# Interleaving the two column pairs of the second-half down projection in the piece plan of both FFN layers

A Trainium2 kernel in raw Bass, reviewed for correctness before it was run.

## The reference

~~~python
import jax, jax.numpy as jnp
from jax import lax
import numpy as np
import math
D_MODEL = 2048
BATCH = 1
SEQ = 256
DEPTH = 1
CHUNK = 64
D_CONV = 1024
CONV_WIDTH = 31
N_HEADS = 16
HEAD_DIM = 64
D_ATTN = N_HEADS * HEAD_DIM
IDX_HEADS = 16
IDX_DIM = 64
TOPK_MAX = 256
Q_BLOCK = 128
N_BRANCH = 2
D_FF = -(-8 * D_MODEL // (3 * 256)) * 256
EPS = 1e-6
SZ_GLU = 2 * D_CONV
SZ_IQ = IDX_HEADS * IDX_DIM
SZ_GATE = N_BRANCH * D_MODEL
OFF_1 = SZ_GLU
OFF_2 = OFF_1 + D_ATTN
OFF_3 = OFF_2 + D_ATTN
OFF_4 = OFF_3 + D_ATTN
OFF_5 = OFF_4 + SZ_IQ
OFF_6 = OFF_5 + IDX_DIM
OFF_7 = OFF_6 + IDX_HEADS
D_IN = OFF_7 + SZ_GATE
def rms_norm(x, g):
    xf = x.astype(jnp.float32)
    y = xf * lax.rsqrt(jnp.mean(xf * xf, axis=-1, keepdims=True) + EPS)
    return (y * g.astype(jnp.float32)).astype(x.dtype)
def layer_norm(x, g, b):
    xf = x.astype(jnp.float32)
    mu = jnp.mean(xf, axis=-1, keepdims=True)
    var = jnp.mean(jnp.square(xf - mu), axis=-1, keepdims=True)
    y = (xf - mu) * lax.rsqrt(var + EPS)
    return (y * g.astype(jnp.float32) + b.astype(jnp.float32)).astype(x.dtype)
def conv_branch(u_glu, w_dw, b_dw, g_ln, b_ln, w_out):
    a, gt = jnp.split(u_glu, 2, axis=-1)
    u = a * jax.nn.sigmoid(gt)
    u = lax.conv_general_dilated(
        u, w_dw[:, None, :], window_strides=(1,),
        padding=[(CONV_WIDTH - 1, 0)],
        dimension_numbers=("NWC", "WIO", "NWC"),
        feature_group_count=D_CONV) + b_dw
    u = jax.nn.silu(layer_norm(u, g_ln, b_ln))
    return u @ w_out
def sparse_attn_branch(q, k, v, q_idx, k_idx, w_idx, w_out):
    B, S = q.shape[0], q.shape[1]
    topk = min(TOPK_MAX, S // 4)
    nblk = S // Q_BLOCK
    qb_all = q.reshape(B, nblk, Q_BLOCK, N_HEADS, HEAD_DIM).transpose(1, 0, 2, 3, 4)
    qi_all = q_idx.reshape(B, nblk, Q_BLOCK, IDX_HEADS, IDX_DIM).transpose(1, 0, 2, 3, 4)
    wi_all = w_idx.reshape(B, nblk, Q_BLOCK, IDX_HEADS).transpose(1, 0, 2, 3)
    k4 = k.reshape(B, S, N_HEADS, HEAD_DIM)
    v4 = v.reshape(B, S, N_HEADS, HEAD_DIM)
    k_idx_f = k_idx.astype(jnp.float32)
    key_chunk = jnp.arange(S) // CHUNK
    idx_scale = (IDX_DIM ** -0.5) * (IDX_HEADS ** -0.5)
    attn_scale = HEAD_DIM ** -0.5
    gather = jax.vmap(lambda t, i: t[i])
    def block(args):
        blk, qb, qib, wb = args
        pos = blk * Q_BLOCK + jnp.arange(Q_BLOCK)
        q_chunk = pos // CHUNK
        admissible = key_chunk[None, :] <= q_chunk[:, None]
        rel = jax.nn.relu(jnp.einsum("bqhd,bsd->bqhs", qib.astype(jnp.float32), k_idx_f))
        score = jnp.einsum("bqhs,bqh->bqs", rel, wb.astype(jnp.float32)) * idx_scale
        score = jnp.where(admissible[None], score, -jnp.inf)
        _, sel = lax.top_k(score, topk)
        valid = key_chunk[sel] <= q_chunk[None, :, None]
        k_sel = gather(k4, sel)
        v_sel = gather(v4, sel)
        logits = jnp.einsum("bqhd,bqkhd->bqhk", qb, k_sel).astype(jnp.float32) * attn_scale
        logits = jnp.where(valid[:, :, None, :], logits, -jnp.inf)
        p = jax.nn.softmax(logits, axis=-1).astype(v4.dtype)
        return jnp.einsum("bqhk,bqkhd->bqhd", p, v_sel)
    out = lax.map(block, (jnp.arange(nblk), qb_all, qi_all, wi_all))
    out = out.transpose(1, 0, 2, 3, 4).reshape(B, S, D_ATTN)
    return out @ w_out
def first_inputs(seed: int = 0) -> dict:
    key = jax.random.key(seed)
    ks = jax.random.split(key, 20)
    f32 = jnp.float32
    def nrm(k, shape, fan_in, gain=1.0):
        return jax.random.normal(k, shape, f32) * (gain * fan_in ** -0.5)
    def ones_noise(k, shape):
        return 1.0 + 0.05 * jax.random.normal(k, shape, f32)
    L = DEPTH
    return {
        "x": jax.random.normal(ks[0], (BATCH, SEQ, D_MODEL), f32),
        "c": jax.random.normal(ks[1], (BATCH, D_MODEL), f32),
        "w_ada": nrm(ks[2], (L, D_MODEL, 6 * D_MODEL), D_MODEL, 0.5),
        "b_ada": 0.02 * jax.random.normal(ks[3], (L, 6 * D_MODEL), f32),
        "g_pre_mix": ones_noise(ks[4], (L, D_MODEL)),
        "w_in": nrm(ks[5], (L, D_MODEL, D_IN), D_MODEL),
        "w_dw": nrm(ks[6], (L, CONV_WIDTH, D_CONV), CONV_WIDTH),
        "b_dw": 0.02 * jax.random.normal(ks[7], (L, D_CONV), f32),
        "g_conv_ln": ones_noise(ks[8], (L, D_CONV)),
        "b_conv_ln": 0.02 * jax.random.normal(ks[9], (L, D_CONV), f32),
        "w_conv_out": nrm(ks[10], (L, D_CONV, D_MODEL), D_CONV),
        "w_attn_out": nrm(ks[11], (L, D_ATTN, D_MODEL), D_ATTN),
        "w_o": nrm(ks[12], (L, D_MODEL, D_MODEL), D_MODEL),
        "g_post_mix": ones_noise(ks[13], (L, D_MODEL)),
        "g_pre_ffn": ones_noise(ks[14], (L, D_MODEL)),
        "w_gate": nrm(ks[15], (L, D_MODEL, D_FF), D_MODEL),
        "w_up": nrm(ks[16], (L, D_MODEL, D_FF), D_MODEL),
        "w_down": nrm(ks[17], (L, D_FF, D_MODEL), D_FF),
        "g_post_ffn": ones_noise(ks[18], (L, D_MODEL)),
    }
def first_block(x, c, w_ada, b_ada, g_pre_mix, w_in, w_dw, b_dw, g_conv_ln, b_conv_ln,
              w_conv_out, w_attn_out, w_o, g_post_mix, g_pre_ffn, w_gate, w_up, w_down,
              g_post_ffn):
    c_act = jax.nn.silu(c)
    for l in range(DEPTH):
        mod = c_act @ w_ada[l] + b_ada[l]
        sh1, sc1, gt1, sh2, sc2, gt2 = jnp.split(mod[:, None, :], 6, axis=-1)
        h = rms_norm(x, g_pre_mix[l]) * (1.0 + sc1) + sh1
        proj = h @ w_in[l]
        u_glu, q, k, v, qi, ki, wi, gates = jnp.split(
            proj, [OFF_1, OFF_2, OFF_3, OFF_4, OFF_5, OFF_6, OFF_7], axis=-1)
        y_conv = conv_branch(u_glu, w_dw[l], b_dw[l], g_conv_ln[l], b_conv_ln[l], w_conv_out[l])
        y_attn = sparse_attn_branch(q, k, v, qi, ki, wi, w_attn_out[l])
        g = jax.nn.sigmoid(gates.astype(jnp.float32)).astype(x.dtype)
        g_conv, g_attn = jnp.split(g, 2, axis=-1)
        mixed = (g_conv * y_conv + g_attn * y_attn) @ w_o[l]
        x = x + gt1 * rms_norm(mixed, g_post_mix[l])
        h = rms_norm(x, g_pre_ffn[l]) * (1.0 + sc2) + sh2
        f = (jax.nn.silu(h @ w_gate[l]) * (h @ w_up[l])) @ w_down[l]
        x = x + gt2 * rms_norm(f, g_post_ffn[l])
    return x
MIX_WIDTH = D_MODEL
ATTN_WIDTH = MIX_WIDTH // 2
CONV_WIDTH_2 = MIX_WIDTH - ATTN_WIDTH
N_HEADS_2 = 8
HEAD_DIM_2 = ATTN_WIDTH // N_HEADS_2
QK_DIM = HEAD_DIM_2 // 2
CONV_K = 3
D_FF_2 = ((8 * D_MODEL + 3 * 256 - 1) // (3 * 256)) * 256
N_BUCKETS = 32
MAX_DISTANCE = 128
NORM_EPS = 1e-6
SUBLN_EPS = 1e-5
IN_COLS = 3 * ATTN_WIDTH + 3 * CONV_WIDTH_2
def rms_norm_2(x, g, eps=NORM_EPS):
    xf = x.astype(jnp.float32)
    y = xf * lax.rsqrt(jnp.mean(xf * xf, axis=-1, keepdims=True) + eps)
    return (y * g.astype(jnp.float32)).astype(x.dtype)
def rel_bucket(dist):
    n = jnp.maximum(dist, 0)
    max_exact = N_BUCKETS // 2
    nf = jnp.maximum(n, max_exact).astype(jnp.float32)
    large = max_exact + (jnp.log(nf / max_exact) / math.log(MAX_DISTANCE / max_exact)
                         * (N_BUCKETS - max_exact)).astype(jnp.int32)
    large = jnp.minimum(large, N_BUCKETS - 1)
    return jnp.where(n < max_exact, n, large)
def diff_attention(q, k, v, lam, rel_bias):
    b, s = q.shape[0], q.shape[1]
    nb = s // Q_BLOCK
    scale = QK_DIM ** -0.5
    k_pos = jnp.arange(s, dtype=jnp.int32)
    q_blocks = q.reshape(b, nb, Q_BLOCK, N_HEADS_2, 2, QK_DIM).transpose(1, 0, 2, 3, 4, 5)
    starts = jnp.arange(nb, dtype=jnp.int32) * Q_BLOCK
    def block(args):
        q_blk, start = args
        q_pos = start + jnp.arange(Q_BLOCK, dtype=jnp.int32)
        dist = q_pos[:, None] - k_pos[None, :]
        bias = jnp.transpose(rel_bias[rel_bucket(dist)], (2, 0, 1)).astype(jnp.float32)
        logits = jnp.einsum('bqhcd,bkhcd->bhcqk', q_blk, k).astype(jnp.float32) * scale
        logits = logits + bias[None, :, None]
        logits = jnp.where(dist >= 0, logits, -jnp.inf)
        p = jax.nn.softmax(logits, axis=-1)
        w = (p[:, :, 0] - lam * p[:, :, 1]).astype(v.dtype)
        return jnp.einsum('bhqk,bkhe->bqhe', w, v)
    o = lax.map(block, (q_blocks, starts))
    return o.transpose(1, 0, 2, 3, 4).reshape(b, s, N_HEADS_2, HEAD_DIM_2)
def short_conv(h, w):
    return lax.conv_general_dilated(
        h, w[:, None, :].astype(h.dtype), window_strides=(1,),
        padding=[(CONV_K - 1, 0)], dimension_numbers=('NWC', 'WIO', 'NWC'),
        feature_group_count=h.shape[-1])
def second_inputs(seed: int = 0) -> dict:
    key = jax.random.key(seed)
    ks = jax.random.split(key, 20)
    f32 = jnp.float32
    nrm = lambda k, shape, s: jax.random.normal(k, shape, f32) * s
    gain = lambda k, shape: 1.0 + 0.05 * jax.random.normal(k, shape, f32)
    return {
        "x": jax.random.normal(ks[0], (BATCH, SEQ, D_MODEL), f32),
        "w_in": nrm(ks[1], (DEPTH, D_MODEL, IN_COLS), D_MODEL ** -0.5),
        "w_out": nrm(ks[2], (DEPTH, MIX_WIDTH, D_MODEL), MIX_WIDTH ** -0.5),
        "lambda_q1": nrm(ks[3], (DEPTH, QK_DIM), 0.1),
        "lambda_k1": nrm(ks[4], (DEPTH, QK_DIM), 0.1),
        "lambda_q2": nrm(ks[5], (DEPTH, QK_DIM), 0.1),
        "lambda_k2": nrm(ks[6], (DEPTH, QK_DIM), 0.1),
        "subln_gain": gain(ks[7], (DEPTH, HEAD_DIM_2)),
        "conv_w": nrm(ks[8], (DEPTH, CONV_K, CONV_WIDTH_2), CONV_K ** -0.5),
        "conv_norm_gain": gain(ks[9], (DEPTH, CONV_WIDTH_2)),
        "rel_bias": nrm(ks[10], (N_BUCKETS, N_HEADS_2), 0.5),
        "w_gate": nrm(ks[11], (DEPTH, D_MODEL, D_FF_2), D_MODEL ** -0.5),
        "w_up": nrm(ks[12], (DEPTH, D_MODEL, D_FF_2), D_MODEL ** -0.5),
        "w_down": nrm(ks[13], (DEPTH, D_FF_2, D_MODEL), D_FF_2 ** -0.5),
        "norm_mix_pre": gain(ks[14], (DEPTH, D_MODEL)),
        "norm_mix_post": gain(ks[15], (DEPTH, D_MODEL)),
        "norm_ffn_pre": gain(ks[16], (DEPTH, D_MODEL)),
        "norm_ffn_post": gain(ks[17], (DEPTH, D_MODEL)),
    }
def second_block(x, w_in, w_out, lambda_q1, lambda_k1, lambda_q2, lambda_k2, subln_gain,
              conv_w, conv_norm_gain, rel_bias, w_gate, w_up, w_down,
              norm_mix_pre, norm_mix_post, norm_ffn_pre, norm_ffn_post):
    b, s, _ = x.shape
    A, C = ATTN_WIDTH, CONV_WIDTH_2
    split_at = [A, 2 * A, 3 * A, 3 * A + C, 3 * A + 2 * C]
    for l in range(DEPTH):
        lambda_init = 0.8 - 0.6 * math.exp(-0.3 * l)
        hn = rms_norm_2(x, norm_mix_pre[l])
        proj = hn @ w_in[l]
        q, k, v, gate_b, gate_c, hc = jnp.split(proj, split_at, axis=-1)
        q = q.reshape(b, s, N_HEADS_2, 2, QK_DIM)
        k = k.reshape(b, s, N_HEADS_2, 2, QK_DIM)
        v = v.reshape(b, s, N_HEADS_2, HEAD_DIM_2)
        lam = (jnp.exp(jnp.sum(lambda_q1[l].astype(jnp.float32) * lambda_k1[l].astype(jnp.float32)))
               - jnp.exp(jnp.sum(lambda_q2[l].astype(jnp.float32) * lambda_k2[l].astype(jnp.float32)))
               + lambda_init)
        a = diff_attention(q, k, v, lam, rel_bias)
        a = rms_norm_2(a, subln_gain[l], SUBLN_EPS) * (1.0 - lambda_init)
        a = a.reshape(b, s, A)
        c = gate_b * short_conv(gate_c * hc, conv_w[l])
        c = rms_norm_2(c, conv_norm_gain[l])
        mix = jnp.concatenate([a, c], axis=-1) @ w_out[l]
        x = x + rms_norm_2(mix, norm_mix_post[l])
        hn = rms_norm_2(x, norm_ffn_pre[l])
        f = (jax.nn.silu(hn @ w_gate[l]) * (hn @ w_up[l])) @ w_down[l]
        x = x + rms_norm_2(f, norm_ffn_post[l])
    return x
def setup_inputs(seed=0):
    out = dict(first_inputs(seed))
    for name, value in second_inputs(seed + 1).items():
        if name != "x":
            out[name + "_2"] = value
    return out
def reference(
    x, c, w_ada, b_ada, g_pre_mix, w_in, w_dw, b_dw, g_conv_ln, b_conv_ln, w_conv_out,
    w_attn_out, w_o, g_post_mix, g_pre_ffn, w_gate, w_up, w_down, g_post_ffn, w_in_2, w_out_2,
    lambda_q1_2, lambda_k1_2, lambda_q2_2, lambda_k2_2, subln_gain_2, conv_w_2,
    conv_norm_gain_2, rel_bias_2, w_gate_2, w_up_2, w_down_2, norm_mix_pre_2, norm_mix_post_2,
    norm_ffn_pre_2, norm_ffn_post_2,
):
    x = first_block(
        x, c, w_ada, b_ada, g_pre_mix, w_in, w_dw, b_dw, g_conv_ln, b_conv_ln, w_conv_out,
        w_attn_out, w_o, g_post_mix, g_pre_ffn, w_gate, w_up, w_down, g_post_ffn,
    )
    return second_block(
        x, w_in_2, w_out_2, lambda_q1_2, lambda_k1_2, lambda_q2_2, lambda_k2_2, subln_gain_2,
        conv_w_2, conv_norm_gain_2, rel_bias_2, w_gate_2, w_up_2, w_down_2, norm_mix_pre_2,
        norm_mix_post_2, norm_ffn_pre_2, norm_ffn_post_2,
    )
_drawn_inputs = setup_inputs
def setup_inputs(seed=0):
    import zlib
    import numpy as np
    out = dict(_drawn_inputs(seed))
    spreads = {}
    factors = {'b_conv_ln': 5.285,
     'g_post_ffn': 2.715,
     'lambda_q2_2': 8.0,
     'lambda_k2_2': 8.0,
     'lambda_q1_2': 8.0,
     'lambda_k1_2': 8.0,
     'subln_gain_2': 2.93}
    for name, (base, spread) in spreads.items():
        noise = np.random.default_rng([zlib.crc32(name.encode()), seed]).standard_normal(out[name].shape)
        drawn = base * np.exp(spread * noise) if base else spread * noise
        out[name] = __import__('jax').numpy.asarray(drawn.astype(out[name].dtype))
    for name, factor in factors.items():
        out[name] = (out[name] * factor).astype(out[name].dtype)
    return out
~~~

## The kernel before

This version passed the check below.

Parts that the change does not touch are left out, as marked.

~~~python
import itertools
from collections import deque, namedtuple
import numpy as np
import concourse.bass as bass
from concourse import mybir
T = 256
D = 2048
KW = 31
FCUT = [(0, 24), (24, 20)]
NRAW = 4
ASIDE = {4: 0, 5: 1, 7: 2}
VEC1 = 112
NSPL = 4
AHEAD = 2
NAPART = 4
ACTK = 24
FIRST = [10, 11, 0, 2, 1, 3, 8, 4, 5, 6]
Unit = namedtuple("Unit", "kind src off kt n tag value")
Piece = namedtuple("Piece", "unit half kt n chunk ks form add")
Form = namedtuple("Form", "raw add side t left")
STAR = 1
DUOS = (0, 1)
R2 = range(2)
FORMS = {1: Form((0, 0), None, 1, 1, ("A", 0, 0)),
# ... lines 25 to 34 left out
DUO = ["g", 1, "g", 5, "g", 6, "g", 7, "g", "g", "u", 4, "u", 2, "u", 3, "u", "u", "u"]
HELD = {1: "s1", 5: "m5", 6: "s2", 7: "s3"}
AFTER = {6: "s1", 7: "s2", 3: "m5"}
# ... lines 38 to 53 left out
class Chunk:
    def __init__(self, kind, j, x, st, first, last, apart, by):
# ... lines 56 to 59 left out
        self.before = None
        self.duo = self.side = None
class Plan:
    def __init__(self):
        self.units, self.pieces, self.chunks = [], [], []
        self.ada_at, self.mark = {}, {}
        self.later, self.owed, self.turn = [], 0.0, 0
        self.ada_no = {}
        self.count = {"ACT": 0, "DVE": 0}
        self.last_of = {}
        self.stars, self.in_duo, self.first_unit = set(), set(), {}
    def ada(self, queue, n):
        for tag in [queue.pop(0) for _ in range(min(n, len(queue)))]:
            self.ada_no[tag] = len(self.ada_no) + 1
            self.ada_at.setdefault(len(self.pieces), []).append(len(self.units))
            self.units.append(Unit("ada", "w_ada", (tag[0] * 16 + tag[1]) * 128 * 2048, 4, 512, tag, self.ada_no[tag]))
    def chunk(self, kind, j, x, by, st=None, first=True, last=True, apart=False, evictions=2):
        if st is None:
            st = self.turn
            self.turn ^= 1
        ch = Chunk(kind, j, x, st, first, last, apart, by)
        ch.before = self.last_of.get(st) if first else None
        self.chunks.append(ch)
        if last:
            for _ in range(evictions):
                self.count[by] += 1
                ch.emptied.append(self.count[by])
            self.last_of[st] = ch
        return ch
    def mm(self, ch, src, off, kt, n, k0, share=0.0):
        for half in range(2):
            h = kt // 2
            ch.p1 = len(self.pieces)
            ch.p0 = ch.p1 if ch.p0 is None else ch.p0
            self.pieces.append(Piece(len(self.units), half, h, n, ch, range(k0 + half * h, k0 + half * h + h), None, None))
        self.units.append(Unit("mm", src, off, kt, n, None, None))
        self.owed += share
        if self.owed >= 1:
            self.owed -= 1
            self.ada(self.later, 1)
    def three(self, chs, src, blocks):
        order = [(ch, half) for half in range(2) for ch in chs]
        for i, c in enumerate(blocks):
            for half in range(2):
                ch, h = order[2 * i + half]
                ch.p1 = len(self.pieces)
                ch.p0 = ch.p1 if ch.p0 is None else ch.p0
                self.pieces.append(Piece(len(self.units), half, 2, 512, ch, range(2 * h, 2 * h + 2), None, None))
            self.units.append(Unit("mm", src, c * 4 * 128 * 2048, 4, 512, None, None))
            yield i
    def cols(self, ch, src, c, kgs, nkg, share=0.0):
        for i, g in enumerate(kgs):
            self.mm(ch, src, (c * nkg + g) * 128 * 2048, 4, 512, 4 * i, share)
    def two(self, chs, srcs, nkg):
        for g in range(nkg):
            for ch, (src, c) in zip(chs, srcs):
                self.mm(ch, src, (c * nkg + g) * 128 * 2048, 4, 512, 4 * g)
    def duo(self, chs, srcs, nkg, order, site):
        def unit(side, g):
            src, first = srcs[side]
            self.in_duo.add(len(self.units))
            self.units.append(Unit("mm", src, (first + g) * 128 * 2048, 4, 512, None, None))
            return len(self.units) - 1
        for side in R2:
            chs[side].duo, chs[side].side = site, side
        star = {}
        rest = [[(g, half) for g in range(nkg) if g != STAR for half in range(2)] for _ in range(2)]
        loaded = {}
        for what in order:
            if what in FORMS:
                f = FORMS[what]
                ch, (side, half) = chs[f.side], f.raw
                for a in sorted({side, *(a for a, _ in f.add or ())}):
                    if a not in star:
                        star[a] = unit(a, STAR)
                        self.stars.add(star[a])
                add = f.add and tuple((star[a], b) for a, b in f.add)
                pc = Piece(star[side], half, 2, 512, ch, range(4 * STAR + 2 * half, 4 * STAR + 2 * half + 2), what, add)
            else:
                side = "gu".index(what)
                ch = chs[side]
                g, half = rest[side].pop(0)
                if half == 0:
                    loaded[side] = unit(side, g)
                pc = Piece(loaded[side], half, 2, 512, ch, range(4 * g + 2 * half, 4 * g + 2 * half + 2), None, None)
            ch.p1 = len(self.pieces)
            ch.p0 = ch.p1 if ch.p0 is None else ch.p0
            self.pieces.append(pc)
        assert not rest[0] and not rest[1]
    def here(self, name):
        self.mark[name] = len(self.pieces)
def make_plan():
    p = Plan()
    early = [(w, c) for c in range(16) for w in (1, 0)]
    p.later += [(2, c) for c in range(16)]
    p.later += [(w, c) for w in (4, 3) for c in range(16)]
    p.ada(early, 4)
    three = [p.chunk("first0", 0, "h", "ACT", st=0, first=True, last=False)]
    three += [p.chunk("part", (0, n), "h", "ACT", st=3 if n % 2 else 1) for n in (1, 2)]
    for i in p.three(three, "w_in", FIRST[:3]):
        p.ada(early, 2)
    for j in range(4):
        for n, c in enumerate(FIRST):
            if (j, n) in [(0, 0), (0, 1), (0, 2)]:
                continue
            if n == 0:
                ch = p.chunk("first0", j, "h", "ACT", st=0, first=j == 0, last=j == 3)
            else:
                ch = p.chunk("part", (j, n), "h", "ACT" if j == 0 else "DVE", st=3 if n % 2 else 1)
            p.mm(ch, "w_in", (c * 4 + j) * 128 * 2048, 4, 512, 4 * j)
            p.ada(early if j < 3 else p.later, int(n < (8 if j else 9)))
    p.here("kiwi")
    p.ada(p.later, 1)
    p.mm(p.chunk("kiwi", 0, "h", "ACT", evictions=1), "w_kiwi", 0, 16, 80, 0)
    p.ada(p.later, 1)
    p.here("k1")
    k1 = p.chunk("k1", 0, "h", "ACT")
    for g in range(4):
        p.mm(k1, "w_in", (7 * 4 + g) * 128 * 2048, 4, 512, 4 * g)
        p.ada(p.later, int(g == 0))
    p.cols(p.chunk("v1", 0, "h", "ACT"), "w_in", 9, range(4), 4)
    p.here("ga")
    p.owed -= 1.5
    for j in range(4):
        p.cols(p.chunk("ga", j, "h", "ACT"), "w_in", 16 + j, range(4), 4, 0.5)
    p.here("gc")
    for j in range(4):
        p.cols(p.chunk("gc", j, "h", "ACT"), "w_in", 12 + j, range(4), 4, 0.65)
    p.here("attn")
    for j in range(4):
        p.cols(p.chunk("attn", j, "at", "DVE"), "w_attn_out", j, range(2), 2, 0.75)
    p.here("conv")
    for j in range(4):
        p.cols(p.chunk("conv", j, "ct", "DVE"), "w_conv_out", j, range(2), 2, 0.5)
    p.here("wo")
    for j in range(4):
        p.cols(p.chunk("wo", j, "mix", "DVE", apart=j == 3), "w_o", j, range(4), 4, 0.7)
    assert not p.later
    p.later += [(5, c) for c in range(16)]
    plan_ffn(p, 0, "")
    assert not p.later
    p.here("in2")
    p.first_unit["in2"] = len(p.units)
    p.two([p.chunk("q2", j, "g0", "ACT") for j in range(2)], [("w_in_2", j) for j in range(2)], 4)
    for j in range(2):
        p.cols(p.chunk("k2", j, "g0", "ACT"), "w_in_2", 2 + j, range(4), 4)
    for j in range(2):
        p.cols(p.chunk("v2", j, "g0", "ACT"), "w_in_2", 4 + j, range(4), 4)
    p.here("conv2")
    for j in range(2):
        p.cols(p.chunk("gatec2", j, "g0", "ACT"), "w_in_2", 8 + j, range(4), 4)
        p.cols(p.chunk("hc2", j, "g0", "DVE"), "w_in_2", 10 + j, range(4), 4)
        p.cols(p.chunk("gateb2", j, "g0", "ACT"), "w_in_2", 6 + j, range(4), 4)
    p.here("out2")
    for c in (0, 2):
        two = []
        for d in range(2):
            two.append(p.chunk("out2a", c + d, "at2", None, last=False))
            p.cols(two[d], "w_out_2", c + d, range(2), 4)
        for d in range(2):
            ch = p.chunk("out2c", c + d, "ct2", "DVE", st=two[d].st, first=False, apart=c + d == 3)
            p.cols(ch, "w_out_2", c + d, range(2, 4), 4)
    plan_ffn(p, 1, "_2")
    p.here("end")
    return p
def plan_ffn(p, layer, ext):
    for part, (f0, fn) in enumerate(FCUT):
        p.here(f"ffn{layer}{part}")
        for c in range(fn // 4):
            if c == int(layer == 0 and part == 0):
                p.first_unit[f"ffn{layer}{part}"] = len(p.units)
            if part == 0 and c == 0:
                chs = [p.chunk("gate", (layer, 0, 0), f"f{layer}", "ACT"), p.chunk("up", (layer, 0, 0), f"f{layer}", "DVE")]
                p.two(chs, [("w_gate" + ext, 0), ("w_up" + ext, 0)], 4)
                p.owed = 0.0
                continue
            if layer in DUOS:
                st = 2 * ((c + part * (layer == 0)) % 2)
                chs = [p.chunk(kind, (layer, part, c), f"f{layer}", "DVE", st=st + i) for i, kind in enumerate(("gate", "up"))]
                p.duo(chs, [("w_gate" + ext, f0 + 4 * c), ("w_up" + ext, f0 + 4 * c)], 4, DUO, ("f", layer))
                continue
            ch = p.chunk("gate", (layer, part, c), f"f{layer}", "ACT")
            p.cols(ch, "w_gate" + ext, f0 // 4 + c, range(4), 4)
            ch = p.chunk("up", (layer, part, c), f"f{layer}", "DVE")
            p.cols(ch, "w_up" + ext, f0 // 4 + c, range(4), 4, 0.25)
        p.here(f"down{layer}{part}")
        p.first_unit[f"down{layer}{part}"] = len(p.units)
        for j in range(4):
            order = {(1, 0, 0): DOWN0, (0, 1, 0): DOWN3, (1, 1, 0): DOWN3, (1, 0, 2): DOWN1, (0, 1, 2): DOWN2, (1, 1, 2): DOWN2}.get((layer, part, j // 2 * 2))
            if order:
                if j % 2 == 0:
                    chs = [p.chunk("down", (layer, part, j + i), f"a{layer}{part}", "DVE", apart=part == 1 and j + i == 3,
                                   st=j + i if part == 0 else 2 + i if layer and j == 0 else None) for i in range(2)]
                    p.duo(chs, [("w_down" + ext, (j + i) * 11 + f0 // 4) for i in range(2)], fn // 4, order, ("d", layer, part))
                continue
            ch = p.chunk("down", (layer, part, j), f"a{layer}{part}", "DVE" if part else "ACT", apart=part == 1 and j == 3,
                         st=2 + j if layer and part else None)
            p.cols(ch, "w_down" + ext, j, range(f0 // 4, (f0 + fn) // 4), 11, 0.67)
class Steps:
    def __init__(self, nc, name, steps):
        self.sem = nc.alloc_semaphore(name)
        self.value = {s: i + 1 for i, s in enumerate(steps)}
        self.n = 0
    def __call__(self, *step):
        return self.sem, self.value[step if len(step) > 1 else step[0]]
    def one(self, *step):
        self.n += 1
        assert self(*step)[1] == self.n, (step, self.n)
        return self.sem, 1
class Waits:
    def __init__(self, engine):
        self.engine, self.passed = engine, {}
    def wait_ge(self, sem, value):
        if self.passed.get(sem.name, 0) < value:
            self.passed[sem.name] = value
            self.engine.wait_ge(sem, value)
class Lane:
    def __init__(self):
        self.jobs, self.n = [], 0
    def begin(self, slot, job):
        self.n += 1
        self.jobs.append([slot, self.n, job])
    def slot(self, s):
        for job in sorted(j for j in self.jobs if j[0] <= s):
            try:
                while job[0] <= s:
                    job[0] = s + next(job[2])
            except StopIteration:
                self.jobs.remove(job)
def build(nc, A):
    f32 = mybir.dt.float32
    f32r = mybir.dt.float32r
    ALU = mybir.AluOpType
    ACT = mybir.ActivationFunctionType
    AX = mybir.AxisListType
    NEG = -1.0e30
    OUTSIDE = -3.0e38
    TAKEN = -3.4e38
    EPS = 1e-6
    LAM0 = 0.8 - 0.6 * float(np.exp(-0.3 * 0))
    P = make_plan()
    M = P.mark
    NP = len(P.pieces)
    def sb(name, shape, dt=f32):
        return nc.alloc_sbuf_tensor(name, [128] + shape, dt)
    X = sb("X", [2, D])
    raw = [sb(f"raw{i}", [4, 512]) for i in range(NRAW)]
    whi = [sb(f"whi{i}", [1024], f32r) for i in range(NSPL)]
    wlo = [sb(f"wlo{i}", [1024], f32r) for i in range(NSPL)]
# ... lines 309 to 312 left out
    GT = sb("GT", [D])
# ... lines 314 to 316 left out
    VECS = sb("VECS", [nv])
    GTC = sb("GTC", [2, 16])
# ... lines 319 to 321 left out
    MA = sb("MA", [2, 16])
    MB = sb("MB", [2, 16])
    STT = sb("STT", [256])
    LC = sb("LC", [8])
    LS = sb("LS", [16])
    SUMS = sb("SUMS", [60])
    WI = sb("WI", [2, 16])
# ... lines 329 to 336 left out
    SS = [at(f"SS{i}", 16384 + 4096 * i, [4, 256]) for i in range(2)]
    VV = at("VV", 24576, [2, 1024])
    GC = at("GC", 16384, [2, D])
# ... lines 340 to 346 left out
    SC = at("SC", 67584, [2, T])
    MK = at("MK", 69632, [2, T])
    RB = at("RB", 41984, [8])
    RD = at("RD", 50176, [384])
    O2 = at("O2", 66560, [2, 1024])
    aside = [at(f"aside{i}", o, [4, 512]) for i, o in enumerate([50176, 58368, 66560])]
    OH = at("OH", 36864, [384])
    PR = [PR0, at("PR1", 71680, [4, T])]
    LAMJ = at("LAMJ", 36864 + 1536, [128])
    CROW = at("CROW", 0, [D])
    LAMV = at("LAMV", 36864 + 2048, [256])
    PART = [at(f"PART{i}", o, [2, 512]) for i, o in enumerate([32768, 0, 4096, 8192, 12288, 46080])]
    rel = [at(f"rel{i}", 75776 + 4096 * i, [2, 512]) for i in range(2)]
    stg = [at(f"stg{i}", 75776 + 2048 * i, [512]) for i in range(6)]
    SG = at("SG", 75776, [2, 512])
    FT = at("FT", 75776 + 4096, [4, T])
# ... lines 363 to 366 left out
    FO = at("FO", 50176, [2, D])
    FO2 = at("FO2", 16384, [2, D])
    GPB = at("GPB", 66560, [D])
    SNP = at("SNP", 66560, [4, 512])
    SH = nc.alloc_sbuf_tensor_at("SH", [128, 4, T], f32r, offset=pr_at)
    S32 = at("S32", 66560 + 4096, [4, T])
    SL = at("SL", 75776 + 2048 * 4, [4, T], f32r)
# ... lines 374 to 381 left out
    BT = at("BT", 41984, [8, 256])
    CB = GT
    raw += [GT[:, :].rearrange("p (a b) -> p a b", a=4), at("rawa", 50176, [4, 512]), at("rawb", 58368, [4, 512]),
            at("rawc", 40960, [4, 512])]
    LENT = [(4, "down01", "in2"), (4, "ffn10", None), (5, "ffn00", "down00"), (6, "ffn00", "down00"), (7, "ffn01", "down01")]
    cv2 = GT[:, :].rearrange("p (c t) -> p c t", c=8)
    MIX = X
    RR = SUMS[:, 56:60]
    GROW = at("GROW", 75776 + 2048 * 6, [128])
    assert P0 + 75776 + 2048 * 6 + 512 <= nc.sbuf_usable_end
    bank = [nc.alloc_psum_tensor(f"bank{i}", [128, 512], f32) for i in range(6)]
    both = nc.alloc_psum_tensor("bank67", [128, 2, 512], f32)
# ... lines 394 to 416 left out
    def tk(t):
        return slice(t * 128, t * 128 + 128)
    def pair(ap, c):
        return ap[:, c:c + 2, :].rearrange("p a b -> p (a b)")
    S = nc.alloc_semaphore
# ... lines 422 to 431 left out
    R = range
    pro_pool = steps("pro_pool", ["zero", "ident"])
    HG = [range(0, 2), range(2, 4), range(4, 8), range(8, 12), range(12, 16)]
# ... lines 435 to 450 left out
    TJ = [(n, t) for n in ("qi0", "qi4", "u0", "u4", "q0", "q4", "k0") for t in R(2)] + ["ki", ("k4", 0), ("k4", 1)]
# ... lines 452 to 463 left out
    TAPS = [(j, hf) for j in R(KW) for hf in R(2)]
    ON_ACT = [j % 4 != 3 for j in R(KW)]
# ... lines 466 to 478 left out
    QT = [(q, t) for q in R(4) for t in R(2)]
    TQ = [(q, t) for t in R(2) for q in R(4)]
    JT = QT
# ... lines 482 to 508 left out
    SITES = [("f", 0), ("f", 1), ("d", 0, 1), ("d", 1, 0), ("d", 1, 1)]
    s_act = {i: steps("s_act_" + "".join(map(str, i)), ["hi"]) for i in SITES}
    s_dve = {i: steps("s_dve_" + "".join(map(str, i)), [*("abcdefghij" if i[0] == "f" else ""), "lo"]) for i in SITES}
    s_pool = {i: steps("s_pool_" + "".join(map(str, i)), list("abcdefghij")) for i in SITES if i[0] == "d"}
    held = {i: steps("held_" + "".join(map(str, i)), [(pc.chunk.j, HELD[pc.form]) for pc in P.pieces
                                                      if pc.chunk.duo == i and pc.form in HELD]) for i in SITES}
    def held_of(ch, name):
        return held[ch.duo](ch.j, name)
    def twin(ch):
        return chunk_of("gate" if ch.kind == "up" else "up", ch.j) if ch.duo[0] == "f" else chunk_of(
            "down", (*ch.j[:2], ch.j[2] ^ 1))
    def held_in(ch, t):
        name = ("s1", "s3", "s2", "m5")[t + 2 * ch.side]
        return held[ch.duo]((ch if ch.side else twin(ch)).j, name)
    silu = {n: steps(f"silu{n}", [(p, c, t) for p, c in d_items for t in R(2)]) for n in DUOS}
    upm = {n: steps(f"upm{n}", [(p, c, t) for p, c in d_items for t in R(2)]) for n in DUOS}
# ... lines 525 to 547 left out
    def chunk_of(kind, j):
        return next(ch for ch in P.chunks if ch.kind == kind and ch.j == j and ch.last)
    def empty(kind, j, t):
        ch = chunk_of(kind, j)
# ... lines 552 to 590 left out
    def raw_of(unit, half):
        return flat(unit)[:, half * 1024:half * 1024 + 1024]
    adds = [p for p in range(NP) if P.pieces[p].add]
    add_no = {p: i + 1 for i, p in enumerate(adds)}
    closing = {}
    for p in range(NP):
        pc = P.pieces[p]
        for t in range(2):
            if pc.form is None or FORMS[pc.form].t == t:
                closing[(pc.chunk, t)] = p
    def piece_aps(p):
        pc = P.pieces[p]
        n = pc.kt * pc.n
        return flat(pc.unit)[:, pc.half * n:pc.half * n + n], high_of(p)[:, 0:n], low_of(p)[:, 0:n]
    b2a = next(ch for ch in reversed(P.chunks) if ch.kind == "out2a")
    homes = []
    for b, oh, ol, read in ((M["ffn00"], 0, 24576, M["wo"]), (M["in2"], 0, 24576, aparts[1].p1 - 3), (M["ffn10"], 50176, 58368, b2a.p1 + 1)):
# ... lines 608 to 614 left out
    XS = {"h": (HTh, HTl), "g0": (HTh, HTl), "f0": (HTh, HTl), "f1": (HTh, HTl), "mix": (HTh, HTl), "at": (ATh, ATl),
          "at2": (ATh, ATl), "ct": (CTh, CTl), "ct2": (CTh, CTl), "a00": (ACTh, ACTl[0]), "a01": (ACTh, ACTl[1]),
          "a10": (ACTh, ACTl[0]), "a11": (ACTh, ACTl[1])}
    def wait_hi(w, x, k, t):
# ... lines 619 to 625 left out
        elif x == "mix":
            w.wait_ge(*mt_act(k // 4, 1))
        elif x == "f0" and k < 4:
            w.wait_ge(*q0_dve[0]("hi", k // 2 * 2, t))
        elif x in ("g0", "f1") and k < 4:
            w.wait_ge(*q0_act[1 if x == "g0" else 2](k, t))
        elif x == "f0":
            w.wait_ge(*part_act[0](k))
        elif x == "g0":
# ... lines 635 to 644 left out
    def wait_lo(w, x, k, t):
# ... lines 646 to 652 left out
        elif x == "mix":
            w.wait_ge(*mt_dve(k // 4, 1))
        elif x == "f0" and k < 4:
            w.wait_ge(*q0_dve[0]("lo", t))
        elif x in ("g0", "f1") and k < 4:
            w.wait_ge(*q0_dve[1 if x == "g0" else 2]("lo", k, t))
        elif x == "f0":
            w.wait_ge(*m_dve("lo", k // 2 * 2))
        elif x == "g0":
# ... lines 662 to 671 left out
    TJ_SRC = {"qi0": (stg[4], stg[5]), "k4": (stg[4], stg[5]), "qi4": (PART[0][:, 0, :], PART[0][:, 1, :]),
# ... lines 673 to 683 left out
    TJ_SLOT = [63, 64, 65, 66, 71, 72, 75, 76, 77, 78, 79, 80, 81, 82, 83, 91, 92]
# ... lines 685 to 690 left out
    WIDE = M["kiwi"]
    JOIN = AHEAD + 2
    GT_SLOT = [M["conv"] + 6, M["down01"] + 1]
# ... lines 694 to 753 left out
    for p in R(NP):
        for unit in [P.pieces[p].unit, *(a for a, _ in P.pieces[p].add or ())]:
            final_piece[unit] = p
    def arrived(w, i):
        w.wait_ge(*landing(i))
    def ahead(s):
        return [p for p in (s + AHEAD, s + AHEAD + 1) if p < NP and (p == s + AHEAD and s <= WIDE or p > s + AHEAD and s >= WIDE)]
    def in_order(s):
        ch = P.pieces[s].chunk
        return not (s in starts or s - 1 in starts or ch.kind == "kiwi" or ch.apart and s > ch.p1 - NAPART)
    uses = list(itertools.accumulate(int(in_order(s)) for s in R(NP)))
    def tensor(e):
# ... lines 766 to 771 left out
        def piece(s):
# ... lines 773 to 775 left out
            if s - 1 in starts:
                return
            pc = P.pieces[s]
            ch = pc.chunk
            hi, lo = high_of(s), low_of(s)
# ... lines 781 to 806 left out
            if pc.form:
                form(s)
                return
            if ch.duo and ch.side:
                for name in ("m5", "s3"):
                    w.wait_ge(*held_of(ch, name))
# ... lines 813 to 815 left out
        def form(s):
            pc = P.pieces[s]
            ch, f = pc.chunk, FORMS[pc.form]
            hi, lo = high_of(s), low_of(s)
            o = bank[2 * ch.st + f.t][:, :]
            if pc.form in AFTER:
                w.wait_ge(*held_of(ch, AFTER[pc.form]))
            if f.left[0] == "S":
                w.wait_ge(*s_act[ch.duo]("hi"))
                w.wait_ge(*s_dve[ch.duo]("lo"))
                left = [[x[:, f.left[1], j * 128:j * 128 + 128] for j in R(2)] for x in (SHs[ch.duo], SLs[ch.duo])]
            else:
                for k in pc.ks:
                    wait_hi(w, ch.x, k, f.left[1])
                    wait_lo(w, ch.x, k, f.left[1])
                left = [[x[:, k, tk(f.left[1])] for k in R(4 * STAR + 2 * f.left[2], 4 * STAR + 2 * f.left[2] + 2)]
                        for x in XS[ch.x]]
            for ps in R(3):
                if ps == 2:
                    w.wait_ge(lo_done, s + 1)
                for j in R(2):
                    i = e.matmul(o, left[ps == 1][j], (lo if ps == 2 else hi)[:, j * 512:j * 512 + 512],
                                 start=pc.form in (1, 5) and ps == 0 and j == 0,
                                 stop=(pc.form in HELD or closing[(ch, f.t)] == s) and ps == 2 and j == 1,
# ... lines 840 to 847 left out
        def one_pass(s, ps, *ts):
            pc = P.pieces[s]
            ch = pc.chunk
            hi, lo = high_of(s), low_of(s)
            xh, xl = XS[ch.x]
            w.wait_ge(hi_done, s + 1)
            for j, t in [(j, t) for j in R(pc.kt) for t in ts]:
# ... lines 855 to 861 left out
                i = e.matmul(bank[2 * ch.st + t][:, :], (xl if ps == 1 else xh)[:, k, tk(t)],
                             (lo if ps == 2 else hi)[:, j * 512:j * 512 + 512],
                             start=ch.first and ps == 0 and s == ch.p0 and j == 0,
                             stop=ch.last and ps == 2 and s == closing[(ch, t)] and j == pc.kt - 1,
                             skip_group_check=bool(ch.duo and ch.side))
            return i
        def first_quarter(n, t):
# ... lines 869 to 884 left out
        def begin(n):
            a = (B0, B1, B2)[n]
            b = a + 1
            ch = P.pieces[a].chunk
            first_quarter(n, 0)
            w.wait_ge(emptied[ch.before.by], ch.before.emptied[-1])
# ... lines 891 to 1160 left out
    def scalar(e):
# ... lines 1162 to 1165 left out
        def split(p):
            src, hi, lo = piece_aps(p)
            arrived(w, P.pieces[p].unit)
            if p in add_no:
                w.wait_ge(add_done, add_no[p])
# ... lines 1171 to 1181 left out
        def evict(ch, ts=R(2)):
            for t in ts:
                B = bank[2 * ch.st + t]
# ... lines 1185 to 1214 left out
                elif ch.kind in ("wo", "out2c"):
# ... lines 1216 to 1228 left out
                    square(stg[i % 6][:, :], B[:, :], SUMS[:, 8 * n + 4 * t + ch.j:8 * n + 4 * t + ch.j + 1]).then_inc(
                        *sq_act[n].one(ch.j, t))
                elif ch.kind == "gate" and not ch.duo:
                    n, part, c = ch.j
                    w.wait_ge(*summed(ch, t))
# ... lines 1234 to 1236 left out
                    e.activation(SG[:, t, :], B[:, :], ACT.Silu,
                                 scale=RR[:, 2 + t:3 + t] if n else 1.0).then_inc(emptied["ACT"], 1)
                elif ch.kind == "down" and ch.j[1] == 0 and not ch.duo:
                    n, _, j = ch.j
                    w.wait_ge(*summed(ch, t))
# ... lines 1242 to 1270 left out
        def hold(p):
            pc = P.pieces[p]
            ch = pc.chunk
            name = HELD[pc.form]
            if ch.duo[-1] == 1 and ch.duo[0] == "d":
                return
            i = ("s1", "s3", "s2", "m5").index(name)
            w.wait_ge(pe_done, p + 1)
            if ch.duo[0] == "d":
                w.wait_ge(*res_dve[2](3, 1))
                dst = FO[:, i % 2, cs(ch.j[2] - 1 + i // 2)]
            else:
# ... lines 1283 to 1289 left out
                dst = SNP[:, i, :]
            copy(dst, bank[2 * ch.st + FORMS[pc.form].t][:, :]).then_inc(*held[ch.duo].one(ch.j, name))
        def gates(n, part, c):
            for t in R(2):
# ... lines 1294 to 1299 left out
            yield 1
        def forms_high(site):
            w.wait_ge(*(s_dve if site[0] == "f" else s_pool)[site]("j"))
            copy(SHs[site][:, :, :], S32s[site][:, :, :]).then_inc(*s_act[site].one("hi"))
            yield 1
        def gate_free(n, part, c):
# ... lines 1306 to 1477 left out
        def xt_copy(c):
            w.wait_ge(*xt_pe(c))
            copy(pair(xT, c), bank[4 + c // 2 % 2][:, :]).then_inc(*xt_act.one(c))
        def xts(*blocks):
            for c in blocks:
# ... lines 1483 to 1625 left out
        def conv2_act():
# ... lines 1627 to 1631 left out
            for c in R(0, 8, 2):
                w.wait_ge(*c2_dve("norm", c + 1))
                copy(pair(CTh, c), cv2[:, c:c + 2, :].rearrange("p a b -> p (a b)")).then_inc(*c2_act.one("hi", c))
            yield 1
        e.dma_start(CROW[0:1, :], A["c"]).then_inc(c_in, 16)
# ... lines 1637 to 1640 left out
        for _ in sqrt_table():
            pass
        w.wait_ge(*pro_dve("sq1"))
        e.activation(rr1, ss1, ACT.Sqrt, bias=eps1, scale=1.0 / D).then_inc(*pro_act.one("root"))
# ... lines 1645 to 1652 left out
        for _ in first_h(0):
            pass
        split(1)
        for c in (4, 6):
# ... lines 1657 to 1705 left out
        for s in R(NP + 1):
            if s == 2:
                for _ in first_h(1):
                    pass
            if s + 1 in starts:
                boundary(starts[s + 1], s)
# ... lines 1712 to 1714 left out
            elif s < WIDE:
                for p in ahead(s):
                    split(p)
            if s - 1 in ends and s - 1 not in last_of:
                evict(ends[s - 1])
            if s and s - 1 < NP and P.pieces[s - 1].form in HELD:
                hold(s - 1)
            lane.slot(s)
            if s >= WIDE:
                for p in ahead(s):
                    split(p)
    def vector(e):
        w = Waits(e)
        lane = Lane()
        M_, A_, S_ = ALU.mult, ALU.add, ALU.subtract
# ... lines 1730 to 1739 left out
        def ada(i):
            which, c = P.units[i].tag
            layer = which // 3
            out = (MB, MA, GTC)[which % 3][:, layer, c:c + 1]
            src = flat(i)
            arrived(w, i)
# ... lines 1746 to 1804 left out
        def evict(ch, ts=R(2)):
            for t in ts:
                B = bank[2 * ch.st + t][:, :]
# ... lines 1808 to 1825 left out
                elif ch.kind in ("wo", "out2c") and ch.j < 3:
                    times_row(final[ch.kind], ch.j, t, B)
                elif ch.kind in ("gate", "up") and ch.duo:
                    n, part, c = ch.j
                    i = t + 2 * (ch.kind == "up")
# ... lines 1831 to 1833 left out
                elif ch.kind == "up":
# ... lines 1835 to 1843 left out
                    m.then_inc(emptied["DVE"], 1)
                elif ch.kind == "down" and (ch.j[1] or ch.duo):
                    n, part, j = ch.j
                    w.wait_ge(*summed(ch, t))
                    if part:
                        w.wait_ge(*empty("down", (n, 0, j), t))
                    if ch.duo:
                        w.wait_ge(*held_in(ch, t))
                    e.tensor_tensor(FO[:, t, cs(j)], B, FO[:, t, cs(j)], A_).then_inc(emptied["DVE"], 1)
                elif ch.kind == "hc2":
                    w.wait_ge(*summed(ch, t))
                    w.wait_ge(*empty("gatec2", ch.j, t))
                    stt(stg[2 + t][:, :], B, RR[:, t:t + 1], stg[2 + t][:, :], M_, M_).then_inc(emptied["DVE"], 1)
            if ch.kind == "up" and ch.duo:
                n, part, c = ch.j
                for t in R(2):
# ... lines 1860 to 2079 left out
        def boundary(n, s):
# ... lines 2081 to 2116 left out
            else:
                rest(n, 1, 0, 1, 2, 3)
        def low_sums(site):
            w.wait_ge(*s_act[site]("hi"))
            e.tensor_tensor(SLs[site][:, :, :], S32s[site][:, :, :], r32(SHs[site][:, :, :]), S_).then_inc(*s_dve[site].one("lo"))
            yield 1
        def take(p):
            pc = P.pieces[p]
            ch = pc.chunk
            if ch.duo[0] != "d" or ch.duo[2] != 1:
                return
            name = HELD[pc.form]
# ... lines 2129 to 2132 left out
            e.tensor_tensor(FO[:, t, cs(j)], bank[2 * ch.st + FORMS[pc.form].t][:, :], FO[:, t, cs(j)], A_).then_inc(
                *held[ch.duo].one(ch.j, name))
        def forms_left(site):
            n = site[1]
            q = 4 * STAR
            xh, xl = XS["f%d" % n]
            (h00, l00), (h01, l01), (h10, l10), (h11, l11) = [
                [r32(x[:, q + 2 * h:q + 2 * h + 2, tk(t)]) for x in (xh, xl)] for t in R(2) for h in R(2)]
            s1, s2, s3, s4 = [tri(S32s[site][:, i, :], 2) for i in R(4)]
            d = s_dve[site]
            w.wait_ge(*res_dve[2 * n](3, 1))
            w.wait_ge(*rows_of(2 * n, 3, 1))
            w.wait_ge(*(g_dve[2](7) if n else m_dve("lo", 6)))
            w.wait_ge(*part_act[2 * n](7))
            for name, out, a, b, op, after in (
# ... lines 2148 to 2154 left out
                if name in "bdfhj":
                    yield 1
            w.wait_ge(*s_act[site]("hi"))
            w.wait_ge(*res_act[2](3, 1) if n else part_act[0](15))
            e.tensor_tensor(SLs[site][:, :, :], S32s[site][:, :, :], r32(SHs[site][:, :, :]), S_).then_inc(*d.one("lo"))
            yield 1
        def join(p):
            (ua, ha), (ub, hb) = P.pieces[p].add
            dst = raw_of(P.pieces[p].unit, P.pieces[p].half)
            arrived(w, ua)
            arrived(w, ub)
# ... lines 2166 to 2168 left out
        def pieces_ahead(s):
            for p in ahead(s):
                if s >= 0:
                    for i in P.ada_at.get(p, ()):
                        ada(i)
                    if s == 2:
                        for _ in first_h(1):
                            pass
                        low(3)
                if s != 1:
                    low(p)
        def norm_modulated():
# ... lines 2181 to 2183 left out
            for q in R(1, 4):
                bs = part_banks(q)
                for i, c in enumerate(R(4 * q, 4 * q + 4, 2)):
# ... lines 2187 to 2197 left out
                    w.wait_ge(*m_dve("full", c + 1))
                    e.tensor_tensor(pair(HTl, c), sg[:, :], r32(pair(HTh, c)), S_).then_inc(*m_dve.one("lo", c))
                if q < 3:
                    for t in R(2):
# ... lines 2202 to 2342 left out
        def conv2():
# ... lines 2344 to 2352 left out
            for c in R(0, 8, 2):
                w.wait_ge(*c2_act("hi", c))
                e.tensor_tensor(pair(CTl, c), cv2[:, c:c + 2, :].rearrange("p a b -> p (a b)"), r32(pair(CTh, c)),
                                S_).then_inc(*c2_dve.one("lo", c))
            yield 1
# ... lines 2358 to 2368 left out
        for _ in first_h(0):
            pass
        for j, s in enumerate((17, 37, 57)):
            lane.begin(s, first_h(j + 2))
# ... lines 2373 to 2415 left out
        for s in R(-AHEAD, NP + 1):
# ... lines 2417 to 2425 left out
            if s - 1 in ends and s - 1 not in last_of and ends[s - 1].kind != "part":
                evict(ends[s - 1])
            if 0 < s <= NP and P.pieces[s - 1].form in HELD:
                take(s - 1)
            if s >= 0:
# ... lines 2431 to 2437 left out
    def gpsimd(e):
        w = Waits(e)
        plus, minus = ALU.add, ALU.subtract
        def forms_left(n, part):
            site, q = ("d", n, part), 4 * STAR
            xh, xl = XS["a%d%d" % (n, part)]
            (h00, l00), (h01, l01), (h10, l10), (h11, l11) = [
                [r32(x[:, q + 2 * h:q + 2 * h + 2, tk(t)]) for x in (xh, xl)] for t in R(2) for h in R(2)]
            s1, s2, s3, s4 = [tri(S32s[site][:, i, :], 2) for i in R(4)]
            d = s_pool[site]
            w.wait_ge(*f_act[n](part, STAR))
            w.wait_ge(*f_dve[n](part, STAR))
# ... lines 2450 to 2487 left out
def tiles(w):
    K, N = w.shape
# ... lines 2490 to 2492 left out
def arrays_of(inp):
# ... lines 2494 to 2524 left out
    out["w_in_2"] = tiles(g["w_in_2"][0])
    for n in ("w_conv_out", "w_attn_out", "w_o", "w_gate", "w_up", "w_down"):
        out[n] = tiles(g[n][0])
    out["w_out_2"] = tiles(g["w_out_2"][0])
    for n in ("w_gate", "w_up", "w_down"):
        out[n + "_2"] = tiles(g[n + "_2"][0])
    return {k: np.ascontiguousarray(v) for k, v in out.items()}
def program(nc, arrays):
    A = {}
    for name, a in arrays.items():
        A[name] = nc.dram_tensor("in_" + name, a.shape, mybir.dt.from_np(a.dtype), kind="ExternalInput").ap()
    A["scratch"] = nc.dram_tensor("scratch", (128, 8, 384), mybir.dt.float32, kind="Internal").ap()
    A["biases"] = nc.dram_tensor("biases", (8, 384), mybir.dt.float32, kind="Internal").ap()
    A["grow"] = nc.dram_tensor("grow", (2, D), mybir.dt.float32, kind="Internal").ap()
    A["out"] = nc.dram_tensor("out", (T, D), mybir.dt.float32, kind="ExternalOutput").ap()
# ... lines 2540 to 2549 left out
~~~

## The change

The seven-form product of a column pair has a slow opening: the helper sums must be formed and the held partial results must leave PSUM before later pieces may run. The change turns the pair planner into a generator, `duo_pieces`. A new `duos` then emits five pieces of columns 0 and 1, four pieces of columns 2 and 3, the rest of the first pair and the rest of the second. Tensor work from one pair should thus cover the waits of the other in the part-1 down projection of each layer, while the arithmetic stays the same.

~~~diff
--- before.py
+++ after.py
@@ -113,9 +113,9 @@
     def two(self, chs, srcs, nkg):
         for g in range(nkg):
             for ch, (src, c) in zip(chs, srcs):
                 self.mm(ch, src, (c * nkg + g) * 128 * 2048, 4, 512, 4 * g)
-    def duo(self, chs, srcs, nkg, order, site):
+    def duo_pieces(self, chs, srcs, nkg, order, site):
         def unit(side, g):
             src, first = srcs[side]
             self.in_duo.add(len(self.units))
             self.units.append(Unit("mm", src, (first + g) * 128 * 2048, 4, 512, None, None))
@@ -144,9 +144,21 @@
                 pc = Piece(loaded[side], half, 2, 512, ch, range(4 * g + 2 * half, 4 * g + 2 * half + 2), None, None)
             ch.p1 = len(self.pieces)
             ch.p0 = ch.p1 if ch.p0 is None else ch.p0
             self.pieces.append(pc)
+            yield pc
         assert not rest[0] and not rest[1]
+    def duo(self, chs, srcs, nkg, order, site):
+        for _ in self.duo_pieces(chs, srcs, nkg, order, site):
+            pass
+    def duos(self, one, other, ahead, inserted):
+        one, other = self.duo_pieces(*one), self.duo_pieces(*other)
+        for pieces, n in ((one, ahead), (other, inserted)):
+            for _ in range(n):
+                next(pieces)
+        for pieces in (one, other):
+            for _ in pieces:
+                pass
     def here(self, name):
         self.mark[name] = len(self.pieces)
 def make_plan():
     p = Plan()
@@ -249,9 +261,15 @@
             if order:
                 if j % 2 == 0:
                     chs = [p.chunk("down", (layer, part, j + i), f"a{layer}{part}", "DVE", apart=part == 1 and j + i == 3,
                                    st=j + i if part == 0 else 2 + i if layer and j == 0 else None) for i in range(2)]
-                    p.duo(chs, [("w_down" + ext, (j + i) * 11 + f0 // 4) for i in range(2)], fn // 4, order, ("d", layer, part))
+                    pair = chs, [("w_down" + ext, (j + i) * 11 + f0 // 4) for i in range(2)], fn // 4, order, ("d", layer, part)
+                    if part == 0:
+                        p.duo(*pair)
+                    elif j == 0:
+                        left = pair
+                    else:
+                        p.duos(left, pair, 5, 4)
                 continue
             ch = p.chunk("down", (layer, part, j), f"a{layer}{part}", "DVE" if part else "ACT", apart=part == 1 and j == 3,
                          st=2 + j if layer and part else None)
             p.cols(ch, "w_down" + ext, j, range(f0 // 4, (f0 + fn) // 4), 11, 0.67)
~~~

## The check

The check is the build for the chip, then a run in the instruction-level simulator with its race detector on. The run must end, and the outputs must be finite and agree with the reference within bounds. The ways it can end:

A. it passes
B. a data race: two accesses to the same memory (SBUF, PSUM or DRAM) that nothing orders, a PSUM bank conflict among them
C. a semaphore race: a wait that different increments can meet, or an increment or clear that is not ordered with a wait and can change what the wait sees
D. deadlock or hang: instructions wait on each other for ever, whether the build finds the cycle, the simulator stops, or the run times out
E. NaN or inf turns up in an output or on the way
F. wrong values: finite, but they differ from the reference by more than the check allows
G. a read of memory that was never written or still holds another tile's data, or an access out of bounds
H. the build refuses the kernel: no space, an operand or instruction that the hardware rules do not allow, or a check of the builder such as low-precision accumulation
I. the chip stops the program with an error

## The review, before the run

**PSUM banks of the two interleaved pairs (least trusted).** A chunk owns `bank[2 * ch.st + t]` for t = 0, 1. The old plan finished one pair before the next began, so both could use the same `st`. The new plan has both open at once, which is sound only if their `st` values are disjoint.

The choice is `st=j + i if part == 0 else 2 + i if layer and j == 0 else None`.

- Layer 1, part 1: j = 0 gives `st` 2 and 3. j = 2 gives None, so `self.turn` supplies 0 and 1. The pairs are disjoint. The preceding ffn11 chunks end with c = 4 on `st` 0 and 1, and their pieces are all earlier in PE order, so that wait can be met.
- Layer 0, part 1: `layer` is 0, so every chunk gets None. `turn` toggles per chunk, so columns 0 and 1 take {0, 1}, and columns 2 and 3 take the same two in the same order. Both pairs use the first four banks.

Layer 0 does take this path: the `order` table has (0, 1, 0) → DOWN3 and (0, 1, 2) → DOWN2, and the new branch tests only `part == 0` and `j == 0`.

**What the tensor engine does there.** `chunk` sets `ch.before = self.last_of.get(st) if first`, and `last_of` is written at creation. So column 2's `before` is column 0, and column 3's is column 1.

The first use of a chunk's banks must wait for the predecessor's eviction. `begin` shows the form: `w.wait_ge(emptied[ch.before.by], ch.before.emptied[-1])`. The matching line for an ordinary piece lies in an omitted part, but the old version needed it for this same pair order.

If the DVE count before down01 is n, column 0 is empty at n+2 and column 1 at n+4. A part-1 pair has 7 form pieces and 2·8 plain ones, 23 in all. PE issues five, then reaches the first inserted piece and waits for at least n+2.

For column 0, DVE raises that count only in `evict`, run from `if s - 1 in ends`, after its last piece. That piece is among the 18 that follow the inserted four in the same in-order PE stream. PE waits for DVE and DVE waits for PE, so the run stops in layer 0.

If the wait were absent, the second pair's starting matmul would hit banks that hold the first pair's open sums. The result would not be a pass.

**Raw weight slots.** Two star units of a pair can be live together, plus a half-used unit, against four `raw` slots and lent slot 4 in down01. The allocation is not shown. Any shortage would also appear as a wait or a build assertion.

**Checked and found safe.**
- `held` steps are built from `P.pieces` order, and `.one` is called in that order, so counts follow the interleaving.
- `emptied` numbers follow chunk creation (0, 1, 2, 3). Pair one still ends before pair two.
- The generator keeps `star`, `rest` and `loaded` per pair. `chs[side].duo` is set at the first `next`. The closing assertion runs when the loops exhaust it.
- `duo` still drains the generator, so the FFN sites and layer 1 part 0 are unchanged.
- `p0`, `p1`, `closing` and `final_piece` are recomputed from the list. The tail, including the `apart` chunk, still belongs to pair two.
- No dtype, shape or formula changes, so numerics are not at risk by themselves.

A: 6%
B: 3%
C: 1%
D: 80%
E: 1%
F: 3%
G: 1%
H: 5%
I: 0%

Forecast: D

## The result

The version deadlocked.

~~~text
DeadlockException: Deadlock detected!
simulate(): machine quiescent with 41 timeline(s) still parked — deadlock:
  core 0 I-12036: parked on SemWait { wait: SyncWait { sync_type: semaphore, id: 126, ant_name: Some("pe_done"), wait_mode: sem_ge_imm, wait_value: Some(526), wait_reg: None }, receive_overhead_ns: 8 }
  core 0 I-19136: parked on DeviceAcquire { device: Engine { engine: PE, component: WAIT_STAGE }, role: OTHER, parts: DeviceParts { mask: 65535, mode: 0 } }
  core 0 I-19136: parked on SemWait { wait: SyncWait { sync_type: semaphore, id: 130, ant_name: Some("dve_emptied"), wait_mode: sem_ge_imm, wait_value: Some(122), wait_reg: None }, receive_overhead_ns: 29 }
  core 0 I-19137: parked on DeviceAcquire { device: Engine { engine: PE, component: WAIT_STAGE }, role: OTHER, parts: DeviceParts { mask: 65535, mode: 0 } }
  core 0 I-19138: parked on DeviceAcquire { device: Engine { engine: PE, component: WAIT_STAGE }, role: OTHER, parts: DeviceParts { mask: 65535, mode: 0 } }
  core 0 I-19139: parked on DeviceAcquire { device: Engine { engine: PE, component: WAIT_STAGE }, role: OTHER, parts: DeviceParts { mask: 65535, mode: 0 } }
  core 0 I-19140: parked on DeviceAcquire { device: Engine { engine: PE, component: WAIT_STAGE }, role: OTHER, parts: DeviceParts { mask: 65535, mode: 0 } }
  core 0 I-19141: parked on DeviceAcquire { device: Engine { engine: PE, component: WAIT_STAGE }, role: OTHER, parts: DeviceParts { mask: 65535, mode: 0 } }
  core 0 I-19142: parked on DeviceAcquire { device: Engine { engine: PE, component: WAIT_STAGE }, role: OTHER, parts: DeviceParts { mask: 65535, mode: 0 } }
  core 0 I-19143: parked on DeviceAcquire { device: Engine { engine: PE, component: WAIT_STAGE }, role: OTHER, parts: DeviceParts { mask: 65535, mode: 0 } }
  core 0 I-19153: parked on DeviceAcquire { device: Engine { engine: PE, component: WAIT_STAGE }, role: OTHER, parts: Devic
~~~

## The repair

A later version passed the same check. Against the failing version:

~~~diff
--- before.py
+++ after.py
@@ -255,19 +255,19 @@
             ch = p.chunk("up", (layer, part, c), f"f{layer}", "DVE")
             p.cols(ch, "w_up" + ext, f0 // 4 + c, range(4), 4, 0.25)
         p.here(f"down{layer}{part}")
         p.first_unit[f"down{layer}{part}"] = len(p.units)
         for j in range(4):
             order = {(1, 0, 0): DOWN0, (0, 1, 0): DOWN3, (1, 1, 0): DOWN3, (1, 0, 2): DOWN1, (0, 1, 2): DOWN2, (1, 1, 2): DOWN2}.get((layer, part, j // 2 * 2))
             if order:
                 if j % 2 == 0:
                     chs = [p.chunk("down", (layer, part, j + i), f"a{layer}{part}", "DVE", apart=part == 1 and j + i == 3,
-                                   st=j + i if part == 0 else 2 + i if layer and j == 0 else None) for i in range(2)]
+                                   st=j + i if part == 0 else 2 + i if j == (0 if layer else 2) else None) for i in range(2)]
                     pair = chs, [("w_down" + ext, (j + i) * 11 + f0 // 4) for i in range(2)], fn // 4, order, ("d", layer, part)
                     if part == 0:
                         p.duo(*pair)
                     elif j == 0:
                         left = pair
                     else:
                         p.duos(left, pair, 5, 4)
                 continue
             ch = p.chunk("down", (layer, part, j), f"a{layer}{part}", "DVE" if part else "ACT", apart=part == 1 and j == 3,
~~~

## Why

**The fault.** The change opens both down pairs of part 1 at once. The bank choice still suits pairs that run one after the other:

`st=j + i if part == 0 else 2 + i if layer and j == 0 else None`

In layer 0 this gives None for all four columns, so `self.turn` supplies `st`. Before down01, 29 chunks have taken a turn: kiwi, k1, v1, twenty from ga to wo, two in ffn00 and four in down00. Column 0 therefore gets 1, column 1 gets 0, column 2 gets 1 and column 3 gets 0. Columns 2 and 0 share banks 2 and 3. Columns 3 and 1 share banks 0 and 1.

`ch.before = self.last_of.get(st) if first else None` makes column 0 the predecessor of column 2.

**The value 122.** DVE evictions before down01 are:
- parts for j = 1 to 3: 27 chunks, 54;
- attn, conv and wo: 8 each, reaching 78;
- ffn00: 2 for the first up and 20 for five duos, reaching 100;
- down00 is emptied by ACT and adds nothing;
- ffn01: five duos, reaching 120.

Column 0's evictions are numbers 121 and 122. The wait of I-19136 on `dve_emptied` at 122 is thus the wait for column 0's banks.

**Order of events.** down01 begins at piece 480 and has 46 pieces. `p.duos(left, pair, 5, 4)` places them as follows:
- 480 to 484 belong to the first pair;
- 485 to 488 belong to the second;
- 489 to 506 are the rest of the first;
- 507 to 525 are the rest of the second.

The waiter is on the tensor engine, in the group 485 to 488. Column 0's last piece comes later in the same stream, in 489 to 506. The holder is the vector engine's `evict(ends[s - 1])` for column 0, which waits on `summed(ch, t)` and so follows that last piece. The tensor engine waits for the eviction, and the eviction waits for matmuls behind the stalled one. The later tensor instructions are parked on WAIT_STAGE.

The other visible wait, `pe_done` at 526, asks for piece 525, the end of down01. It is a consequence of the stall.

**The repair.** `2 + i if j == (0 if layer else 2) else None` gives layer 0's columns 2 and 3 `st` 2 and 3. Columns 0 and 1 keep the turns 1 and 0. The last user of `st` 2 and 3 is ffn01 at c = 4, since `st = 2 * ((c + part * (layer == 0)) % 2)` gives 2 there. Its gate is empty at 118 and its up at 120. All its pieces precede down01, so the waits can be met.

This is a cure. The two pairs now own different banks, and the order on each bank still stands. Layer 1 resolves to the same values as before. Layer 0 takes two fewer turns, so the parity for later chunks is unchanged. The repair leaves `duo_pieces`, `duos` and the counts 5 and 4 alone, so the interleaving itself and the raw weight slots were not the fault.

**Not settled.** The engine of I-12036 is not named. No line before the message breaks off is named as the vector engine's own wait. The value 122 rather than 124 implies that column 2 opens before column 3, but the order in `DOWN2` is not otherwise confirmed.

## On a chip

A chip would very likely hang too: the Trainium skill's page "Debugging Trainium Hangs" names unsatisfiable semaphore waits as a cause of hangs, and its page "TensorE: Matmul & The Clock Gate" says matmuls start and complete in program order. The stalled matmul would therefore hold back the ones whose eviction it needs. No chip run is shown.

## The review in hindsight

The review named the cause and chose the right letter. The deciding step was to evaluate the `st` expression per layer instead of reading only its layer 1 branch: "`layer` is 0, so every chunk gets None." It then joined this to `last_of` being written at creation, so that "column 2's `before` is column 0", and placed column 0's eviction behind the inserted pieces in the tensor engine's stream.

Its "at least n+2" is the tool's 122, since n is 120. It left n as a symbol although the plan functions allow the count.

It kept raw-slot shortage as an open suspicion. The repair leaves the slots alone and passes, so that suspicion was unfounded.

## What to carry to other kernels

When two sequences that shared an accumulator in turn are interleaved, recompute the bank of each for every layer and branch, including those that fall to a default such as a toggling counter. For each "previous user" link fixed at planning time, check that the previous user's last instruction still comes earlier in the waiting engine's stream. If it now comes later, an in-order engine waits for its own future work. Give the overlapping sequences different banks, and check that the first write to each new bank still waits until its former user has been emptied, and that this wait can be met.
